# Start-up, carry scheduling and tail of a chunked WKV kernel: constant loads and PE warm-up, matmul order, slots of the small state work, final stores

A Trainium2 kernel in Tile, reviewed for correctness before it was run.

## The reference

~~~python
import numpy as np
def setup_inputs():
    batch, seq_len, d_model = (16, 2048, 256)
    return {'w': np.random.randn(d_model).astype(np.float32) * 0.1, 'u': np.random.randn(d_model).astype(np.float32), 'k': np.random.randn(batch, seq_len, d_model).astype(np.float32), 'v': np.random.randn(batch, seq_len, d_model).astype(np.float32)}
def reference(w: np.ndarray, u: np.ndarray, k: np.ndarray, v: np.ndarray) -> np.ndarray:
    batch, seq_len, d_model = k.shape
    output = np.zeros_like(v)
    for b in range(batch):
        aa = np.zeros(d_model, dtype=np.float32)
        bb = np.zeros(d_model, dtype=np.float32)
        pp = np.full(d_model, -1e+38, dtype=np.float32)
        for t in range(seq_len):
            kk = k[b, t, :].copy()
            vv = v[b, t, :].copy()
            ww = u + kk
            qq = np.maximum(pp, ww)
            e1 = np.exp(pp - qq)
            e2 = np.exp(ww - qq)
            output[b, t, :] = (e1 * aa + e2 * vv) / (e1 * bb + e2 + 1e-08)
            ww = pp - w + kk
            qq = np.maximum(ww, kk)
            e1 = np.exp(ww - qq)
            e2 = np.exp(kk - qq)
            aa = e1 * aa + e2 * vv
            bb = e1 * bb + e2
            pp = qq
    return output.astype(np.float32)
import numpy as _np_drawn
_drawn = setup_inputs
def setup_inputs():
    _np_drawn.random.seed(64133007)
    return _drawn()
~~~

## The kernel before

This version passed the check below.

~~~python
from contextlib import ExitStack
import concourse.bass as bass
import concourse.tile as tile
from concourse import bass_utils, mybir
from concourse._compat import with_exitstack
F32 = mybir.dt.float32
F32R = mybir.dt.float32r
BF16 = mybir.dt.bfloat16
ALU = mybir.AluOpType
ACT = mybir.ActivationFunctionType
@with_exitstack
def kernel_body(
    ctx: ExitStack,
    tc: tile.TileContext,
    w: bass.AP,
    u: bass.AP,
    k: bass.AP,
    v: bass.AP,
    out: bass.AP,
):
    nc = tc.nc
    K = tc.keep_in_program_order
    PE, DVE, SC, POOL, SP = nc.tensor, nc.vector, nc.scalar, nc.gpsimd, nc.sync
    B, T, Dm = k.shape
    HS = 64
    TC = 2 * HS
    NST = T // TC
    D = 2 * Dm
    NP = 4 * NST
    RING = 12
    AHEAD = 6
    LAG = 10
    RS = 2.0 ** -20
    CAP = 54.0
    consts = ctx.enter_context(tc.tile_pool(name="consts", bufs=1))
    kpool = ctx.enter_context(tc.tile_pool(name="kpool", bufs=AHEAD))
    vpool = ctx.enter_context(tc.tile_pool(name="vpool", bufs=6))
    vbpool = ctx.enter_context(tc.tile_pool(name="vbpool", bufs=4))
    rpool = ctx.enter_context(tc.tile_pool(name="rpool", bufs=2))
    opool = ctx.enter_context(tc.tile_pool(name="opool", bufs=3))
    small = ctx.enter_context(tc.tile_pool(name="small", bufs=2))
    tiny = ctx.enter_context(tc.tile_pool(name="tiny", bufs=1))
    ps = ctx.enter_context(tc.tile_pool(name="ps", bufs=1, space=bass.MemoryType.PSUM))
    K(SC.preload_act_table_set("natural_log_exp_and_others"))
    kr_of, vr_of, VB = {}, {}, {}
    def v_mode(n):
        return "dma" if n >= 9 and n % 4 == 1 else "dve"
    def load(n, kq=None, vq=None):
        c, p = divmod(n, 4)
        src = [x[4 * p:4 * p + 4, c * TC:(c + 1) * TC, :].rearrange("n t d -> t n d") for x in (k, v)]
        kr = kpool.tile([128, 4, Dm], F32, tag="kr", name="kr")
        K((kq or POOL).dma_start(out=kr, in_=src[0]))
        kr_of[n] = kr
        if v_mode(n) == "dma":
            vb = vbpool.tile([128, 4, Dm], BF16, tag="vb", name="vb")
            K(POOL.dma_start(out=vb, in_=src[1]))
            VB[n] = vb
        else:
            vr = vpool.tile([128, 4, Dm], F32, tag="vr", name="vr")
            K((vq or POOL).dma_start(out=vr, in_=src[1]))
            vr_of[n] = vr
    wuf = consts.tile([128, 2, Dm], F32, tag="wuf", name="wuf")
    K(POOL.memset(wuf, 0.0))
    M1 = consts.tile([128, 128], F32, tag="M1", name="M1")
    I1 = consts.tile([128, 128], F32, tag="I1", name="I1")
    K(DVE.memset(M1, -1.0))
    K(DVE.memset(I1, 0.0))
    for r, x, eng in ((0, w, SP), (1, u, SC)):
        K(eng.dma_start(out=wuf.rearrange("(g r) n d -> r g n d", r=32)[r], in_=bass.AP(
            tensor=x.tensor, offset=x.offset, ap=[[0, 4], [0, 2], list(x.ap[0])])))
    load(0, SP, SC)
    GE, NE = ALU.is_ge, ALU.not_equal
    def select(ap, cmp, fill, base, cm, pattern):
        K(POOL.affine_select(out=ap, in_=ap, pattern=pattern, compare_op=cmp,
                             fill=fill, base=base, channel_multiplier=cm))
    def matrix(name, dt):
        return consts.tile([128, 128], dt, tag=name, name=name)
    def fill(ap, value):
        K(DVE.memset(ap.bitcast(F32) if ap.dtype == F32R else ap, value))
    select(M1, GE, 0.0, -1, -1, [[1, 128]])
    select(I1, NE, 1.0, 0, -1, [[1, 128]])
    COf = matrix("COf", F32)
    for q in range(2):
        K(POOL.iota(COf[64 * q:64 * q + 64, :], pattern=[[0, 2], [1, HS]], base=-HS // 2 - q, channel_multiplier=0,
                    allow_small_or_imprecise_dtypes=True))
    for g in (2, 3):
        select(COf, NE, 1.0, -32 * g - 1, 1, [[0, 128]])
    for n in range(1, AHEAD):
        load(n)
    NLE, NLZ, CO = matrix("NLE", F32R), matrix("NLZ", F32R), matrix("CO", F32R)
    K(DVE.tensor_scalar(NLE, M1, 0.5, None, ALU.add))
    for h in range(2):
        fill(NLE[HS * h:HS * h + HS, HS * (1 - h):HS * (2 - h)], 0.0)
    K(DVE.tensor_tensor(NLZ, NLE, I1, ALU.add))
    WU = consts.tile([128, D], F32R, tag="WU", name="WU")
    K(DVE.tensor_copy(WU, wuf.rearrange("p n d -> p (n d)")))
    K(DVE.tensor_copy(CO, COf))
    mats = {}
    def sum_matrices():
        OH = consts.tile([128, 56], BF16, tag="OH", name="OH")
        fill(OH, 0.0)
        for h in range(2):
            fill(OH[HS * h:HS * h + HS, 24 + h:25 + h], 1.0)
            fill(OH[HS * h:HS * h + 1, 32 + h:33 + h], 1.0)
        Sel = consts.tile([128, 3, 2, 2, 4, 2], F32, tag="Sel", name="Sel")
        fill(Sel, 0.0)
        for j, r in ((0, 64), (1, 0), (2, 8)):
            for h in range(2):
                select(Sel[:, j, h], NE, 1.0, -r - h, 1, [[-16, 2], [-2, 4], [-32, 2]])
        mats["OH"], mats["Sel"] = OH, Sel.rearrange("p a h n c i -> p (a h) n (c i)")
    def out_matrices():
        Lx = matrix("Lx", F32)
        K(DVE.tensor_single_scalar(Lx, M1, -1.0, op=ALU.mult))
        for h in range(2):
            select(Lx, NE, 1.0, -(HS * h + HS - 1), 1, [[0, 128]])
        for h in range(2):
            fill(Lx[HS * h:HS * h + HS, HS * (1 - h):HS * (2 - h)], 0.0)
        for name, x, s in (("Id", I1, 1.0), ("IdN", I1, RS), ("L", Lx, 1.0), ("LN", Lx, RS)):
            t = matrix(name, BF16)
            K(DVE.tensor_single_scalar(t, x, s, op=ALU.mult))
            mats[name] = t
    EZR = consts.tile([128, 4, RING, 2, D], BF16, tag="EZR", name="EZR")
    KM = {}
    PS = ps.tile([128, 8, D], F32, tag="PS", name="PS")
    DENB, NUMB, MISC = PS[:, 4:6, :], PS[:, 6, :], PS[:, 7, :]
    TURNS = 9
    def half(n, z):
        j = (2 * n + z) % 3 if n < TURNS else z
        return PS[:, 2 * j:2 * j + 2, :]
    def ez(n):
        return EZR[:, :, n % RING]
    def round_k(n):
        km = consts.tile([128, 4, Dm], F32R, tag=f"km{n % 2}", name="km") if n < 2 else KM[n - 2]
        K(DVE.tensor_copy(km, kr_of.pop(n)))
        KM[n] = km
    def logs(n):
        km = KM[n].rearrange("p (i n) d -> p i (n d)", i=2)
        def rows(q):
            for i in range(2):
                g = 32 * (2 * q + i)
                K(PE.matmul(half(n, q)[:, i, :], CO[g:g + 1 + q, :], WU[g:g + 1 + q, :], start=True, stop=False,
                            tile_position=(g, 0), skip_group_check=True))
        def steps(q):
            for i in range(2):
                K(PE.matmul(half(n, q)[:, i, :], (NLE, NLZ)[q], km[:, i, :], start=False, stop=True,
                            skip_group_check=True))
        if n < TURNS:
            for q in range(2):
                rows(q)
                steps(q)
        else:
            rows(0)
            rows(1)
            steps(0)
            steps(1)
    def exps(n):
        if n < TURNS:
            for q in range(2):
                K(SC.activation(ez(n)[:, q], half(n, q), ACT.Exp))
        else:
            K(SC.activation(ez(n)[:, 0:2], PS[:, 0:4, :].rearrange("p (q i) x -> p q i x", q=2), ACT.Exp))
    def cast_v(n):
        mode = v_mode(n)
        if mode == "dma":
            return
        vb = vbpool.tile([128, 4, Dm], BF16, tag="vb", name="vb")
        vr = vr_of.pop(n)
        if mode == "act":
            K(SC.activation(vb, vr, ACT.Copy))
        elif mode == "pool":
            K(POOL.tensor_copy(vb, vr))
        else:
            K(DVE.tensor_copy(vb, vr))
        VB[n] = vb
    def times_v(n):
        vb = VB.pop(n).rearrange("p (i n) d -> p i (n d)", i=2)
        K(DVE.tensor_mul(ez(n)[:, 2:4], ez(n)[:, 0:2], vb.unsqueeze(1).broadcast_to([128, 2, 2, D])))
    st = {}
    LL = consts.tile([128, 2, 2 * NST + 2, 32], F32, tag="LL", name="LL")
    A_of = [consts.tile([128, 8, 32], F32, tag=f"A{j}", name=f"A{j}") for j in range(2)]
    AB_of = [consts.tile([128, 2, 2, 32], F32, tag=f"AB{j}", name=f"AB{j}") for j in range(2)]
    CB_of = [consts.tile([128, 4, 128], BF16, tag=f"CB{j}", name=f"CB{j}") for j in range(2)]
    def state_start():
        for t in CB_of:
            K(DVE.memset(t, 0.0))
        K(DVE.memset(LL[:, 1, 1:2, :], 0.0))
        K(DVE.memset(A_of[1][:, 5:6, :], 100.0))
        K(DVE.memset(AB_of[0][:, :, 0, :], 0.0))
    def sums(c):
        t = MISC[:, 0:Dm]
        for p in range(4):
            for o in range(2):
                x = 24 - 16 * o - 2 * p
                for j in range(4):
                    q, i = divmod(j, 2)
                    K(PE.matmul(t[32 * j:32 * j + 32, :], mats["OH"][:, x:x + 32],
                                ez(4 * c + p)[:, 2 * q, i, Dm * o:Dm * o + Dm],
                                start=p == 0 and o == 0, stop=p == 3 and o == 1,
                                tile_position=(0, 32 * j), skip_group_check=True))
        st[c, "tot"] = t
    def copy_sums(c):
        ts = tiny.tile([128, Dm], F32, tag="ts", name="ts")
        K(DVE.tensor_copy(ts, st.pop((c, "tot"))))
        st[c, "ts"] = ts
    def turn(c):
        TS = MISC[:, 0:192].rearrange("p (a n e m) -> p a n e m", a=6, n=2, e=2)
        ts = st.pop((c, "ts"))
        for e in range(2):
            K(PE.matmul(TS[:, :, :, e, :], ts[:, 128 * e:128 * e + 128], mats["Sel"], start=True, stop=True,
                        skip_group_check=True))
        st[c, "TS"] = TS.rearrange("p a n e m -> p a (n e m)")
    def state_logs(c):
        K(SC.activation(LL[:, :, 2 * c + 2:2 * c + 4, :],
                        st[c, "TS"][:, 2:6, :].rearrange("p (a h) x -> p a h x", a=2), ACT.Ln))
    def state_offsets(c):
        A, last = A_of[c % 2], A_of[(c + 1) % 2]
        nF = tiny.tile([128, 2, 32], F32, tag="nF", name="nF")
        K(DVE.scalar_tensor_tensor(nF, LL[:, 1, 2 * c + 1:2 * c + 3, :], -1.0, LL[:, 1, 2 * c + 2:2 * c + 4, :],
                                   ALU.mult, ALU.subtract))
        for h in range(2):
            K(DVE.tensor_add(A[:, 6 + h, :], last[:, 5, :] if h == 0 else A[:, 4, :], nF[:, h, :]))
            K(DVE.scalar_tensor_tensor(A[:, 4 + h, :], LL[:, 0, 2 * c + 2 + h, :], -1.0, A[:, 6 + h, :],
                                       ALU.mult, ALU.min))
        K(DVE.tensor_sub(A[:, 0:2, :], A[:, 4:6, :], A[:, 6:8, :]))
        K(DVE.tensor_scalar(A[:, 2:4, :], A[:, 6:8, :], -1.0, CAP, ALU.mult, ALU.min))
    def state_weights(c):
        G = tiny.tile([128, 6, 32], F32, tag="G", name="G")
        K(SC.activation(G, A_of[c % 2][:, 0:6, :], ACT.Exp))
        st[c, "G"] = G
    def state_chain(c):
        G, TS = st.pop((c, "G")), st.pop((c, "TS"))
        AB, nxt = AB_of[c % 2], AB_of[(c + 1) % 2]
        tb = tiny.tile([128, 2, 2, 32], F32, tag="tb", name="tb")
        x, y = [tiny.tile([128, 2, 32], F32, tag=f"x{h}", name=f"x{h}") for h in range(2)]
        K(DVE.tensor_mul(x, AB[:, :, 0, :], G[:, 0, :].unsqueeze(1).broadcast_to([128, 2, 32])))
        K(DVE.tensor_mul(tb, TS[:, 0:4, :].rearrange("p (a h) x -> p a h x", a=2),
                         G[:, 4:6, :].unsqueeze(1).broadcast_to([128, 2, 2, 32])))
        K(DVE.tensor_add(AB[:, :, 1, :], x, tb[:, :, 0, :]))
        CB = CB_of[c % 2]
        K(DVE.tensor_mul(bass.AP(tensor=CB.tensor, offset=CB.offset, ap=[list(CB.ap[0]), [64, 2], [32, 2], [129, 4], [4, 8]]),
                         AB.rearrange("p a h (b m) -> p a h b m", b=4),
                         G[:, 2:4, :].rearrange("p h (b m) -> p h b m", b=4).unsqueeze(1).broadcast_to([128, 2, 2, 4, 8])))
        K(DVE.tensor_mul(y, AB[:, :, 1, :], G[:, 1, :].unsqueeze(1).broadcast_to([128, 2, 32])))
        K(DVE.tensor_add(nxt[:, :, 0, :], y, tb[:, :, 1, :]))
    def turn_back(c):
        t = MISC[:, 0:128]
        for b in range(4):
            K(PE.matmul(t, CB_of[c % 2][:, b, :], mats["Id"], start=b == 0, stop=b == 3,
                        skip_group_check=True))
        st[c, "CT"] = t
    def inject(c):
        cb = small.tile([128, 128], BF16, tag="cb", name="cb")
        K(DVE.tensor_copy(cb, st.pop((c, "CT"))))
        r0 = 4 * c % RING
        for q in range(2):
            for h in range(2):
                r, x = HS * h + HS - 1, 32 * (2 * q + h)
                K(SP.dma_start(
                    out=EZR[r:r + 1, 2 * (1 - q), r0:r0 + 4, :, :].rearrange("o p i (b x) -> o (p i b) x", b=4),
                    in_=cb[x:x + 32, :]))
    RD, OT = {}, {}
    def den(n):
        for m, q in (("L", 0), ("Id", 1)):
            for i in range(2):
                K(PE.matmul(DENB[:, i, :], mats[m], ez(n)[:, q, i, :], start=q == 0, stop=q == 1,
                            skip_group_check=True))
    def recip(n):
        rd = rpool.tile([128, 2, D], F32, tag="rd", name="rd")
        K(SC.activation(rd, DENB, ACT.Ln, scale=RS))
        K(SC.activation(rd, rd, ACT.Exp, scale=-1.0))
        RD[n] = rd
    def num(n, bank, i):
        for m, q in (("LN", 2), ("IdN", 3)):
            K(PE.matmul(bank, mats[m], ez(n)[:, q, i, :], start=q == 2, stop=q == 3, skip_group_check=True))
    def mult(n, bank, i):
        if n not in OT:
            OT[n] = opool.tile([128, 4, Dm], F32, tag="ot", name="ot")
        o, rd = OT[n].rearrange("p (i n) d -> p i (n d)", i=2), RD[n]
        K(DVE.tensor_mul(o[:, i, :], bank, rd[:, i, :]))
    def store(n):
        RD.pop(n)
        c, p = divmod(n, 4)
        K(POOL.dma_start(out=out[4 * p:4 * p + 4, c * TC:(c + 1) * TC, :].rearrange("n t d -> t n d"),
                         in_=OT.pop(n)))
    later = {}
    for c in range(NST):
        s = 4 * c + 3
        for slot, where, f in ((s + 1, "pe", sums), (s + 2, "mid", copy_sums), (s + 2, "pe", turn),
                               (s + 3, "act", state_logs), (s + 3, "last", state_offsets),
                               (s + 4, "act", state_weights), (s + 4, "last", state_chain),
                               (s + 5, "nums", turn_back), (s + 5, "mid", inject)):
            later.setdefault((slot, where), []).append((f, c))
    def small_work(n, where):
        for f, c in later.pop((n, where), []):
            f(c)
    round_k(0)
    logs(0)
    state_start()
    cast_v(0)
    round_k(1)
    for n in range(NP + LAG + 2):
        q, qp = n - LAG, n - LAG - 1
        live, out_q, out_qp = n < NP, 0 <= q < NP, 0 <= qp < NP
        if n + AHEAD < NP:
            load(n + AHEAD)
        drain = n > NP
        if drain and out_qp:
            H = PS[:, 2 * (n % 2):2 * (n % 2) + 2, :]
            for i in range(2):
                num(qp, H[:, i, :], i)
        elif out_qp:
            num(qp, NUMB, 0)
        if out_q:
            den(q)
        small_work(n, "nums")
        if live:
            exps(n)
        small_work(n, "act")
        if out_q:
            recip(q)
        if drain and out_qp:
            mult(qp, H, slice(0, 2))
            store(qp)
        elif out_qp:
            mult(qp, NUMB, 0)
        small_work(n, "mid")
        if n + 2 < NP:
            round_k(n + 2)
        if out_qp and not drain:
            num(qp, NUMB, 1)
            mult(qp, NUMB, 1)
            store(qp)
        if live:
            times_v(n)
        if n + 1 < NP:
            cast_v(n + 1)
            logs(n + 1)
        if n == 1:
            sum_matrices()
        if n == 3:
            out_matrices()
        small_work(n, "pe")
        small_work(n, "last")
    assert not later
_INS = ['w', 'u', 'k', 'v']
_OUTS = [((16, 2048, 256), 'float32')]
def kernel(**inputs):
    import numpy as _np
    import concourse.bacc as _bacc
    import concourse.tile as _tile
    from concourse import mybir as _mybir
    from concourse.bass_utils import run_bass_kernel_spmd as _run
    nc = _bacc.Bacc("TRN2", target_bir_lowering=False, num_devices=1)
    arrays, args = {}, []
    for name in _INS:
        a = _np.ascontiguousarray(inputs[name])
        if a.dtype.kind in "iu":
            a = a.astype(_np.int64)
        arrays[f"in_{name}_dram"] = a
        args.append(nc.dram_tensor(f"in_{name}_dram", a.shape, _mybir.dt.from_np(a.dtype), kind="ExternalInput").ap())
    for i, (shape, dtype) in enumerate(_OUTS):
        dt = _mybir.dt.from_np(_np.dtype(dtype))
        args.append(nc.dram_tensor(f"out_{i}_dram", shape, dt, kind="ExternalOutput").ap())
    with _tile.TileContext(nc) as tc:
        kernel_body(tc, *args)
    r = _run(nc, [arrays], core_ids=[0])
    got = tuple(r.results[0][f"out_{i}_dram"] for i in range(len(_OUTS)))
    return got[0]
~~~

## The change

The change shortens both ends of the kernel. At the start, `wuf` is cleared on VectorE, the `w`/`u` rows load on the ScalarE queue, and fourteen matmuls on a zero tile warm the PE array; the row matmuls become full 32-row tiles that are issued before the step matmuls. At the end, the carry work of the last two chunks moves to earlier slots, and the final reciprocal and stores are split so that they overlap. The state work also gets a new "chain" position ahead of `times_v`, and the DMA-cast share of `v` moves to p = 3.

~~~diff
--- before.py
+++ after.py
@@ -43,9 +43,9 @@
     ps = ctx.enter_context(tc.tile_pool(name="ps", bufs=1, space=bass.MemoryType.PSUM))
     K(SC.preload_act_table_set("natural_log_exp_and_others"))
     kr_of, vr_of, VB = {}, {}, {}
     def v_mode(n):
-        return "dma" if n >= 9 and n % 4 == 1 else "dve"
+        return "dma" if n >= 9 and n % 4 == 3 else "dve"
     def load(n, kq=None, vq=None):
         c, p = divmod(n, 4)
         src = [x[4 * p:4 * p + 4, c * TC:(c + 1) * TC, :].rearrange("n t d -> t n d") for x in (k, v)]
         kr = kpool.tile([128, 4, Dm], F32, tag="kr", name="kr")
@@ -58,18 +58,20 @@
         else:
             vr = vpool.tile([128, 4, Dm], F32, tag="vr", name="vr")
             K((vq or POOL).dma_start(out=vr, in_=src[1]))
             vr_of[n] = vr
-    wuf = consts.tile([128, 2, Dm], F32, tag="wuf", name="wuf")
-    K(POOL.memset(wuf, 0.0))
     M1 = consts.tile([128, 128], F32, tag="M1", name="M1")
     I1 = consts.tile([128, 128], F32, tag="I1", name="I1")
+    wuf = consts.tile([128, 2, Dm], F32, tag="wuf", name="wuf")
+    idle = consts.tile([128, D], BF16, tag="idle", name="idle")
     K(DVE.memset(M1, -1.0))
     K(DVE.memset(I1, 0.0))
-    for r, x, eng in ((0, w, SP), (1, u, SC)):
-        K(eng.dma_start(out=wuf.rearrange("(g r) n d -> r g n d", r=32)[r], in_=bass.AP(
-            tensor=x.tensor, offset=x.offset, ap=[[0, 4], [0, 2], list(x.ap[0])])))
-    load(0, SP, SC)
+    K(DVE.memset(idle, 0.0))
+    K(DVE.memset(wuf, 0.0))
+    load(0, SP, SP)
+    for r, g0, x in ((0, 0, w), (1, 2, u)):
+        K(SC.dma_start(out=wuf.rearrange("(g r) n d -> r g n d", r=32)[r, g0:4], in_=bass.AP(
+            tensor=x.tensor, offset=x.offset, ap=[[0, 4 - g0], [0, 2], list(x.ap[0])])))
     GE, NE = ALU.is_ge, ALU.not_equal
     def select(ap, cmp, fill, base, cm, pattern):
         K(POOL.affine_select(out=ap, in_=ap, pattern=pattern, compare_op=cmp,
                              fill=fill, base=base, channel_multiplier=cm))
@@ -137,23 +139,18 @@
         km = KM[n].rearrange("p (i n) d -> p i (n d)", i=2)
         def rows(q):
             for i in range(2):
                 g = 32 * (2 * q + i)
-                K(PE.matmul(half(n, q)[:, i, :], CO[g:g + 1 + q, :], WU[g:g + 1 + q, :], start=True, stop=False,
+                K(PE.matmul(half(n, q)[:, i, :], CO[g:g + 32, :], WU[g:g + 32, :], start=True, stop=False,
                             tile_position=(g, 0), skip_group_check=True))
         def steps(q):
             for i in range(2):
                 K(PE.matmul(half(n, q)[:, i, :], (NLE, NLZ)[q], km[:, i, :], start=False, stop=True,
                             skip_group_check=True))
-        if n < TURNS:
-            for q in range(2):
-                rows(q)
-                steps(q)
-        else:
-            rows(0)
-            rows(1)
-            steps(0)
-            steps(1)
+        rows(0)
+        rows(1)
+        steps(0)
+        steps(1)
     def exps(n):
         if n < TURNS:
             for q in range(2):
                 K(SC.activation(ez(n)[:, q], half(n, q), ACT.Exp))
@@ -265,10 +262,11 @@
                 K(PE.matmul(DENB[:, i, :], mats[m], ez(n)[:, q, i, :], start=q == 0, stop=q == 1,
                             skip_group_check=True))
     def recip(n):
         rd = rpool.tile([128, 2, D], F32, tag="rd", name="rd")
-        K(SC.activation(rd, DENB, ACT.Ln, scale=RS))
-        K(SC.activation(rd, rd, ACT.Exp, scale=-1.0))
+        for i in (slice(0, 1), slice(1, 2)) if n == NP - 1 else (slice(0, 2),):
+            K(SC.activation(rd[:, i, :], DENB[:, i, :], ACT.Ln, scale=RS))
+            K(SC.activation(rd[:, i, :], rd[:, i, :], ACT.Exp, scale=-1.0))
         RD[n] = rd
     def num(n, bank, i):
         for m, q in (("LN", 2), ("IdN", 3)):
             K(PE.matmul(bank, mats[m], ez(n)[:, q, i, :], start=q == 2, stop=q == 3, skip_group_check=True))
@@ -277,23 +275,40 @@
             OT[n] = opool.tile([128, 4, Dm], F32, tag="ot", name="ot")
         o, rd = OT[n].rearrange("p (i n) d -> p i (n d)", i=2), RD[n]
         K(DVE.tensor_mul(o[:, i, :], bank, rd[:, i, :]))
     def store(n):
+        c, p = divmod(n, 4)
         RD.pop(n)
-        c, p = divmod(n, 4)
         K(POOL.dma_start(out=out[4 * p:4 * p + 4, c * TC:(c + 1) * TC, :].rearrange("n t d -> t n d"),
                          in_=OT.pop(n)))
+    def last_outputs(n, H):
+        c, p = divmod(n, 4)
+        for i in range(2):
+            mult(n, H[:, i, :], i)
+            for j, eng in ((0, SP), (1, SC)):
+                b = 4 * p + 2 * i + j
+                K(eng.dma_start(out=out[b, c * TC:(c + 1) * TC, :], in_=OT[n][:, 2 * i + j, :]))
     later = {}
     for c in range(NST):
         s = 4 * c + 3
-        for slot, where, f in ((s + 1, "pe", sums), (s + 2, "mid", copy_sums), (s + 2, "pe", turn),
-                               (s + 3, "act", state_logs), (s + 3, "last", state_offsets),
-                               (s + 4, "act", state_weights), (s + 4, "last", state_chain),
-                               (s + 5, "nums", turn_back), (s + 5, "mid", inject)):
+        plan = [(s + 1, "pe", sums), (s + 2, "mid", copy_sums), (s + 2, "pe", turn),
+                (s + 3, "act", state_logs), (s + 3, "chain", state_offsets),
+                (s + 4, "act", state_weights), (s + 4, "chain", state_chain),
+                (s + 5, "nums", turn_back), (s + 5, "mid", inject)]
+        if c == NST - 2:
+            plan[-2:] = [(s + 4, "pe", turn_back), (s + 4, "last", inject)]
+        if c == NST - 1:
+            plan = [(s, "pe", sums), (s, "last", copy_sums), (s + 1, "nums", turn),
+                    (s + 1, "act", state_logs), (s + 1, "mid", state_offsets),
+                    (s + 2, "act", state_weights), (s + 2, "mid", state_chain),
+                    (s + 2, "pe", turn_back), (s + 2, "last", inject)]
+        for slot, where, f in plan:
             later.setdefault((slot, where), []).append((f, c))
     def small_work(n, where):
         for f, c in later.pop((n, where), []):
             f(c)
+    for _ in range(14):
+        K(PE.matmul(MISC, idle[:, 0:128], idle, start=True, stop=True, skip_group_check=True))
     round_k(0)
     logs(0)
     state_start()
     cast_v(0)
@@ -317,9 +332,11 @@
             exps(n)
         small_work(n, "act")
         if out_q:
             recip(q)
-        if drain and out_qp:
+        if qp == NP - 1:
+            last_outputs(qp, H)
+        elif drain and out_qp:
             mult(qp, H, slice(0, 2))
             store(qp)
         elif out_qp:
             mult(qp, NUMB, 0)
@@ -329,8 +346,9 @@
         if out_qp and not drain:
             num(qp, NUMB, 1)
             mult(qp, NUMB, 1)
             store(qp)
+        small_work(n, "chain")
         if live:
             times_v(n)
         if n + 1 < NP:
             cast_v(n + 1)
~~~

## The check

The check is the build for the chip, then a run in the instruction-level simulator with its race detector on. The run must end, and the outputs must be finite and agree with the reference within bounds. The ways it can end:

A. it passes
B. a data race: two accesses to the same memory (SBUF, PSUM or DRAM) that nothing orders, a PSUM bank conflict among them
C. a semaphore race: a wait that different increments can meet, or an increment or clear that is not ordered with a wait and can change what the wait sees
D. deadlock or hang: instructions wait on each other for ever, whether the build finds the cycle, the simulator stops, or the run times out
E. NaN or inf turns up in an output or on the way
F. wrong values: finite, but they differ from the reference by more than the check allows
G. a read of memory that was never written or still holds another tile's data, or an access out of bounds
H. the build refuses the kernel: no space, an operand or instruction that the hardware rules do not allow, or a check of the builder such as low-precision accumulation
I. the chip stops the program with an error

## The review, before the run

**MISC, PSUM bank 7 (least trust).** Three users share the same columns: `sums` (`MISC[:, 0:Dm]`), `turn` (`MISC[:, 0:192]`) and `turn_back` (`MISC[:, 0:128]`). Each result must be read before the next user writes.

For ordinary chunks s = 4c+3. `turn_back(c)` runs at (4c+8, "nums"), `inject(c)` copies it at (4c+8, "mid"), and `sums(c+1)` follows at (4c+8, "pe"). That order is safe.

The two special plans meet in one slot:
- c = 14 has s = 59, so `(s + 4, "pe", turn_back), (s + 4, "last", inject)` lands at 63 "pe" and 63 "last".
- c = 15 has s = 63, so `(s, "pe", sums), (s, "last", copy_sums)` also lands at 63 "pe" and 63 "last".

`later` is filled in order of c, so the traced order is `turn_back(14)`, `sums(15)`, `inject(14)`, `copy_sums(15)`. `sums(15)` covers all 128 partitions (four column tiles of 32) and columns 0:256, with `start` on each tile's first matmul. The carry in columns 0:128 is gone before `K(DVE.tensor_copy(cb, st.pop((c, "CT"))))` reads it.

Tile orders that copy after `sums(15)`, because it follows in the trace. The result is therefore not a race, and no stale-tile rule fires, since everything is one `PS` tile. The copy simply picks up the wrong finite data.

**What the wrong data does.** In `sums`, partitions 64–127 are j = 2, 3. They hold sums of `ez(...)[:, 2, i]`, which is E·v and signed. `inject` with q = 1 sends `cb[64:128]` to `EZR[r, 0, ...]`, the denominator's carry row, which `L` adds with weight 1.

At the first step of a half, `L` contributes only that row, so DENB = injected + E1. About half the injected values are negative. Their exponents are random-walk sums over 64 normal draws, the same spread as E1's, so many of the 4096 batch-channel pairs go below zero.

`recip` then takes `ACT.Ln` of a negative number, for n = 56..59 (den at trips 66–69). That should be NaN, and Exp carries it to the output. If the simulator's Ln were finite there, chunk 14 would still be grossly wrong. Chunk 15's carry comes from `AB_of` and TS, so it is unaffected.

**Checked and found safe**
- c = 15 after that slot: `copy_sums` at 63 "last", `turn` at 64 "nums", TS last read by `state_chain` at 65 "mid", `turn_back` at 65 "pe". TS(14) is read at 63 "chain", before `turn_back(14)`.
- Row matmuls with K = 32: `wuf` is cleared, `w` sits at rows 0/32/64/96 and `u` only at 65/97. All `COf` rows are finite, so the extra rows add zero.
- `rows(0), rows(1), steps(0), steps(1)` for n < TURNS: the two halves use different bank pairs, and `exps` of the earlier users precedes them.
- Warm-up: `idle` is written first; bank 7 is later restarted with `start=True`.
- `vb` slots: at most two DMA tiles plus VB[n] and VB[n+1], so 4 of 4, as before. `vr` peaks at 6 of 6, with loads 9 and 10 now included.
- `last_outputs`: qp = 63 at n = 74, where `H` is bound. Batch 4p+2i+j matches the tile's `(i n)` split.
- Split `recip`: slices keep three dimensions and cover both banks.
- EZR ring: injections at 63 and 65 precede den(56) at 66 and den(60) at 70.
- Every slot is at most 75, so `assert not later` holds.
- Engine order shows no cycle; the single-buffer `tiny` tiles are consumed before reuse.

Chances: A 3%, B 3%, C 1%, D 2%, E 66%, F 21%, G 2%, H 2%, I 0%.

Forecast: E.

## The result

The version produced NaN or inf.

~~~text
NonfiniteError: dt.float32@PS_141_set+2048:[[4096, 128], [1, 1024]]_acted has 36883 nan elements, 28.139495849609375%
~~~

## The repair

A later version passed the same check. Against the failing version:

~~~diff
--- before.py
+++ after.py
@@ -295,7 +295,7 @@
                 (s + 4, "act", state_weights), (s + 4, "chain", state_chain),
                 (s + 5, "nums", turn_back), (s + 5, "mid", inject)]
         if c == NST - 2:
-            plan[-2:] = [(s + 4, "pe", turn_back), (s + 4, "last", inject)]
+            plan[-2:] = [(s + 4, "pe", turn_back), (s + 4, "pe", inject)]
         if c == NST - 1:
             plan = [(s, "pe", sums), (s, "last", copy_sums), (s + 1, "nums", turn),
                     (s + 1, "act", state_logs), (s + 1, "mid", state_offsets),
~~~

## Why

**The fault.** Two special plans put work in the same slot, and all of it goes through PSUM bank 7, `MISC`. With NST = 16, c = 14 has s = 59, so

`plan[-2:] = [(s + 4, "pe", turn_back), (s + 4, "last", inject)]`

falls at trip 63. c = 15 has s = 63, so `(s, "pe", sums), (s, "last", copy_sums)` falls at trip 63 too.

`later` is filled in order of c, and `small_work(n, "pe")` runs before `small_work(n, "last")`. The traced order at trip 63 is therefore:

1. `turn_back(14)` writes chunk 14's carry to `MISC[:, 0:128]`.
2. `sums(15)` writes `MISC[:, 0:Dm]`, that is columns 0:256. Its four column tiles (`tile_position=(0, 32 * j)`) cover all 128 partitions, and each opens with `start=p == 0 and o == 0`, so nothing of the carry remains.
3. `inject(14)` runs `K(DVE.tensor_copy(cb, st.pop((c, "CT"))))`. `st[c, "CT"]` is only a view of the bank, so the copy takes chunk 15's data.
4. `copy_sums(15)` reads the same data, which is what it wants.

The dependencies follow program order. The copy is properly ordered after `sums(15)`, so the result is wrong data, not a race.

**From wrong carry to NaN.** In `sums`, j = 2 and 3 (partitions 64 to 127) read `ez(4 * c + p)[:, 2 * q, i, ...]` with q = 1. Slot 2 is the product with v, which is signed. `inject` sends `cb[x:x + 32, :]` with q = 1, the same partitions, to EZR slot `2 * (1 - q)` = 0, rows 63 and 127. `L` adds these rows with weight 1 at every step of their half.

Denominators that should be positive thus receive signed terms. Where the total is negative, `ACT.Ln` in `recip` has no real result.

**The message.** A `PS` row has 8 · 512 = 4096 elements. Offset 2048 is bank 4, and `[1, 1024]` is two banks, so the operand covers `DENB`. The `Exp` of `exps` also reads that range in some trips below `TURNS`, but the repair leaves those trips unchanged and passes, so the reader here is taken to be the `Ln` in `recip`. The full width means `slice(0, 2)`, which rules out n = 63. Out of 128 · 1024 = 131072 elements, 36883 are NaN, or 28.14 %.

The carry goes to ring places 8 to 11 (4 · 14 % 12 = 8), which hold n = 56 to 59. The first of them to be used is `den(56)` at trip 66. A share below one half fits signed carries that growing positive sums outweigh later in each half, though the exact share was not derived.

**The repair.** It changes only where `inject` sits for c = 14, from "last" to "pe". Appended in plan order ahead of c = 15, the list at (63, "pe") becomes `turn_back(14)`, `inject(14)`, `sums(15)`. The copy now reads the carry before the bank is written again, and the write has to wait for that read. This cures the cause and does not merely silence the check.

As nothing else in the file differs, the rest of the change is cleared of this failure: the warm-up, the 32-row `rows`, the "chain" position, the split `recip` and `last_outputs`.

**Not settled.** The message names no n, so `den(56)` is inferred from program order. It also does not show `DENB` before the activation. Negative finite input is the reading the code supports, and the passing repair agrees with it.

## On a chip

Yes: the instruction order is fixed by the code, and the PSUM page of the Trainium skill says a matmul that opens a group overwrites the data at its output, so chunk 14's carry would be lost on the chip as well. Its outputs would be wrong without any error being needed; whether Ln of a negative number gives NaN there or some finite value is not shown.

## The review in hindsight

The review named the fault and the letter. The deciding step was to put numbers on both special plans and see them meet: c = 14 at "63 "pe" and 63 "last"", c = 15 "also lands at 63 "pe" and 63 "last"". It then wrote out the order inside the slot and compared the column ranges 0:128 and 0:256.

The second useful step was to follow the wrong data by partition, from j = 2, 3 in `sums` to the denominator row in `inject`. That separated NaN from merely wrong values.

One imprecision: it says partitions 64–127 "hold sums". Half of those rows are single first-step products, because `fill(OH[HS * h:HS * h + 1, 32 + h:33 + h], 1.0)` picks one row. They are signed too, so the conclusion stands.

## What to carry to other kernels

When work is moved to an earlier slot of a software pipeline, list every user of each shared PSUM region in the new slot, in the order the code issues them, and check that each result is copied out before the next writer. Pay most attention where two special cases, such as the last two chunks, land in the same trip. Automatic dependency tracking keeps the program order of conflicting accesses to one tile, so a reader placed after the next writer of that tile gets the wrong data in good order and no race is reported. A value saved as a view of a shared bank is not a copy.
